# A change to a kernel

A Trainium2 kernel in raw Bass. Each change is traced through the code before it is run; then its result is given, and at the end why.

## The inputs

From the reference program:

~~~python
D_MODEL = 1024
BATCH = 1
SEQ = 256
DEPTH = 2
F32 = jnp.float32
RMS_EPS = 1e-6
NEG = -1e30
N_ATTN_HEADS = 8
ATTN_HEAD_DIM = 64
ATTN_WIDTH = N_ATTN_HEADS * ATTN_HEAD_DIM
REL_BUCKETS = 32
REL_MAX_DIST = 1024
SSD_HEADS = 24
SSD_HEAD_DIM = 64
SSD_INNER = SSD_HEADS * SSD_HEAD_DIM
SSD_GROUPS = 4
SSD_STATE = 128
SSD_CONV = 4
SSD_CHUNK = 128
SSD_XBC = SSD_INNER + 2 * SSD_GROUPS * SSD_STATE
SWA_KV_HEADS = 2
SWA_WINDOW = 128
SWA_BLOCK = 128
GDN_HEADS = 12
GDN_HEAD_DIM = 128
GDN_INNER = GDN_HEADS * GDN_HEAD_DIM
GDN_CONV = 4
GDN_CHUNK = 64
MOBA_BLOCK = 256
MOBA_TOPK = 3
MOBA_QBLOCK = 128
FFN_DIM = 2816
FFN_CONV = 3
MIX_WIDTH = SSD_INNER + ATTN_WIDTH
AB_SIZES = (SSD_INNER, SSD_XBC, SSD_HEADS, ATTN_WIDTH, SWA_KV_HEADS * ATTN_HEAD_DIM, SWA_KV_HEADS * ATTN_HEAD_DIM)
AB_COLS = sum(AB_SIZES)
AB_SPLITS = tuple(int(v) for v in np.cumsum(AB_SIZES)[:-1])
CD_COLS = sum(CD_SIZES)
CD_SPLITS = tuple(int(v) for v in np.cumsum(CD_SIZES)[:-1])
~~~

The reference program's inputs, by name, type and shape:

~~~text
x: float32 [1, 256, 1024]
c: float32 [1, 1024]
rel_bias: float32 [32, 8]
norm_w: float32 [2, 4, 1024]
ada_w: float32 [2, 1024, 6144]
ada_b: float32 [2, 6144]
ab_w_in: float32 [1, 1024, 4888]
ab_w_out: float32 [1, 2048, 1024]
ssd_conv_w: float32 [1, 4, 2560]
ssd_conv_b: float32 [1, 2560]
ssd_dt_bias: float32 [1, 24]
ssd_a_log: float32 [1, 24]
ssd_d: float32 [1, 24]
ssd_norm_w: float32 [1, 1536]
swa_sinks: float32 [1, 8]
cd_w_in: float32 [1, 1024, 7704]
cd_w_out: float32 [1, 2048, 1024]
gdn_conv_w: float32 [1, 4, 4608]
gdn_dt_bias: float32 [1, 12]
gdn_a_log: float32 [1, 12]
gdn_norm_w: float32 [1, 128]
ffn_w_up: float32 [2, 1024, 5632]
ffn_conv_w: float32 [2, 3, 5632]
ffn_conv_b: float32 [2, 5632]
ffn_w_down: float32 [2, 2816, 1024]
~~~

## The kernel

This version passes the check below. Parts that the changes do not touch are left out, as marked.

~~~python
from contextlib import ExitStack
import numpy as np
import concourse.bass as bass
from concourse import mybir
F32 = mybir.dt.float32
F32R = mybir.dt.float32r
ACT = mybir.ActivationFunctionType
ALU = mybir.AluOpType
AX = mybir.AxisListType
ds = bass.ds
P = 128
D_MODEL, SEQ = 1024, 256
# ... lines 13 to 20 left out
EPS_COL = 1e-6
XBC_T, ZT, GQ_T, MIX_T = 20, 12, 36, 16
def layout():
    parts, n = {}, 0
    for name, count in (("dt0", 1), ("conv0", XBC_T), ("q0", 4), ("k0", 1), ("v0", 1), ("z0", ZT), ("out0", MIX_T),
                        ("up0", 2 * FT), ("down0", FT), ("dt1", 1), ("conv1", GQ_T), ("q1", 4), ("k1", 4), ("v1", 4),
                        ("z1", ZT), ("out1", MIX_T), ("up1", 2 * FT), ("down1", FT)):
        parts[name] = (n, count)
        n += count
    return parts, n
PARTS, UNITS = layout()
ADA_UNITS = 2 * 6 * DT
ADA_QUADS = 13
# ... lines 34 to 40 stand in the diff
    PRM[_name] = PRM_COLS
    PRM_COLS += _rows
PRM_G = -(-PRM_COLS // P)
ROW = {"dt_bias0": 0, "a_log0": 24, "d": 48, "sinks": 72, "dt_bias1": 80, "a_log1": 92}
ROW_COLS = 104
LEVELS = 6
CST, CST_COLS = {}, 0
for _name, _n in (("ident", 128), ("ident_wrap", 64), ("ones", 128), ("triu", 128), ("triu_chunk", 128), ("same_chunk", 128),
                  ("reverse", 128), ("keep", 128), ("keep_chunk", 64), ("level", LEVELS * 64),
                  ("ident_chunk", 64), ("pick", 255), ("eps", 1)):
    CST[_name] = CST_COLS
    CST_COLS += _n
def constants():
# ... lines 54 to 85 left out
def build(nc, w_dram, ada_dram, x_dram, prm_dram, row_dram, cst_dram, bucket_dram, rel_dram, scratch, out_dram):
    with ExitStack() as ctx:
        sem = lambda name: ctx.enter_context(nc.semaphore(name))
        cursor = [-(-nc.sbuf_base // 32) * 32]
        def sb(name, shape, dt=F32, at=None):
            size = int(np.prod(shape[1:])) * 4
            off = cursor[0] if at is None else at
            t = nc.alloc_sbuf_tensor_at(name, [P] + list(shape[1:]), dt, offset=off)
            if at is None:
                cursor[0] += -(-size // 32) * 32
            return t
        def region(size):
            at = -(-cursor[0] // 32) * 32
            cursor[0] = at + size
            return at
        KB = 1024
# ... lines 102 to 105 left out
        w_hi = sb("w_hi", [P, 4, 4, P], F32R)
        w_lo = sb("w_lo", [P, 4, 4, P], F32R)
        cst = sb("cst", [P, CST_COLS])
        prm = sb("prm", [P, PRM_G * P])
        rows = sb("rows", [P, ROW_COLS])
        mods = sb("mods", [P, 2, 6, DT])
        gain = sb("gain", [P, 2, 4, DT])
        c_cols = sb("c_cols", [P, DT])
        small = sb("small", [P, 34, 48])
        at_hi, at_lo = region(22 * KB), region(22 * KB)
        a_hi = sb("a_hi", [P, 22, SEQ], F32R, at=at_hi)
        a_lo = sb("a_lo", [P, 22, SEQ], F32R, at=at_lo)
        arena = region(78 * KB)
# ... lines 119 to 124 stand in the diff
        ada_sum = sb("ada_sum", [P, 2, 4, P], at=extra + 8 * KB)
        assert cursor[0] <= nc.sbuf_usable_end, (cursor[0], nc.sbuf_usable_end)
        conv0 = sb("conv0", [P, XBC_T, SEQ], at=arena)
        conv1 = sb("conv1", [P, GQ_T, SEQ], at=arena)
        convs = (conv0, conv1)
        zs = sb("zs", [P, ZT, SEQ], at=arena + 36 * KB)
        y_junk = sb("y_junk", [P, NB, 2, 512], at=arena)
        x_junk = sb("x_junk", [P, NB, D_MODEL], at=arena)
        yr = sb("yr", [P, DT, SEQ], at=arena)
        yn = sb("yn", [P, NB, 2, 512], at=arena + 8 * KB)
        diag = sb("diag", [P, NB, P], at=arena + 22 * KB)
        g_low, g_high = (sb(f"g_rows{i}", [P, 2, 512], at=arena + at * KB) for i, at in enumerate((16, 64)))
        yg = sb("yg", [P, 2, SEQ], at=arena + 24 * KB)
# ... lines 138 to 185 left out
        PB = [ctx.enter_context(nc.psum_tensor(f"proj{i}", [P, 512], F32)) for i in range(4)]
        AB = [ctx.enter_context(nc.psum_tensor(f"acc{i}", [P, 512], F32)) for i in range(4)]
        BANKS = PB + AB
        ada_ps = AB[3]
# ... lines 190 to 193 left out
        acc = lambda k: AB[k // 2][:, (k % 2) * SEQ:(k % 2 + 1) * SEQ]
        y_bank = lambda a, b: AB[2 * b + a]
# ... lines 196 to 201 left out
        ada_rows_mm, ada_copied = sem("ada_rows_mm"), sem("ada_copied")
        ada_terms, ada_added, mods_read = sem("ada_terms"), sem("ada_added"), sem("mods_read")
        act_step, dve_step = sem("act_step"), sem("dve_step")
        rel_ones, prm_turned, prm_ready, c_ready = (sem(n) for n in ("rel_ones", "prm_turned", "prm_ready", "c_ready"))
        vec_mm, vec_copied, hankel_mm, bias_ready = (sem(n) for n in ("vec_mm", "vec_copied", "hankel_mm", "bias_ready"))
# ... lines 207 to 256 left out
        before = {n: max((m for m in freed if m < n and bank_id(m) == bank_id(n)), default=None) for n in freed}
# ... lines 258 to 261 left out
            span = 8 if name[:-1] == "down" else 4
            groups = 0 if name[:-1] == "out" else 1 if name[:-1] == "down" else max(cnt - 4, 0) // span
            if groups > 0:
                with e.Fori(0, groups) as g:
                    i = g * (span // 4)
                    for j in range(4, 4 + span):
                        step(4 * i + j, i, j)
            for k in range(min(4, cnt) + span * groups, cnt):
                step(k, 0, k)
        def w_half(n, a):
            s = (2 * n + a) % 4
            return w_hi[:, s], w_lo[:, s], raw[:, n % 4, 4 * a:4 * a + 4]
# ... lines 274 to 280 stand in the diff
        names = {}
        def S(name, a=0, n=48, p0=0, p1=P):
            names.setdefault(name, len(names))
            assert len(names) <= 34
            return small[p0:p1, names[name], a:a + n]
        NORM_AT = {"y_ms": 0, "y_part": 4, "y_rms": 6, "y_inv": 8, "x_ms": 10, "x_rms": 12, "x_inv": 14, "root_table": 16, "x_part": 17}
        M = lambda name, a, n: S("norm", NORM_AT[name] + a, n)
        def bc(ap, *shape):
            return ap.broadcast_to(list(shape))
        def one(ap):
            return ap.rearrange("p (a t) -> p a t", a=1)
        last_copy = {q: freed[PARTS[q][0] + PARTS[q][1] - 1][1] for q in ("k0", "v0", "z0", "k1", "v1", "z1")}
        O_BANK = (AB[3], PB[2])
        Y_BANK = (AB[2], AB[3], PB[2])
# ... lines 295 to 311 left out
        V_BANK = (PB[0], PB[1])
        OUT_STEPS = [(g, b) for g in range(GH // 4) for b in range(NB)]
        SCAN_O = (PB[1], AB[0], AB[1])
        row_half = lambda c: slice(c % 2 * GC, c % 2 * GC + GC)
        SCAN = [(c, g) for c in range(SEQ // GC) for g in range(GH // 4)]
        block = ctx.enter_context(nc.Block())
        @block.sync
        def _(sp):
            def load_w(n, i=0):
                if n >= 4:
                    sp.wait_ge(w_split, 8 * i + 2 * n - 6)
                sp.dma_start(raw[:, n % 4].rearrange("p (o a) b -> p o (a b)", o=1),
# ... lines 324 to 330 stand in the diff
                        sp.wait_ge(ada_rows_mm, (m - size) // 4 + 1)
                sp.dma_start(slot.rearrange("p o a b -> p o (a b)"), ada_dram[:, m:m + 1, :]).then_inc(ada_landed[m % 8], 16)
            def stream(n0, end):
                if end - n0 >= 4:
                    with sp.Fori(0, (end - n0) // 4) as i:
                        for j in range(4):
                            load_w(n0 + j, i)
                for n in range(n0 + (end - n0) // 4 * 4, end):
                    load_w(n)
            def hankel_load(v):
                src = bass.AP(tensor=scratch.tensor, offset=v * 384, ap=[[1, P], [768, AH], [1, SEQ]])
                sp.dma_start(hankels[v][:, :, :], src).then_inc(hankel_landed, 16)
            sp.dma_start(prm_rows[:, :, :], prm_dram).then_inc(in_landed[0], 16)
            sp.dma_start(cst[:, :], cst_dram).then_inc(in_landed[1], 16)
            for m in range(4):
                load_ada(m)
            sp.dma_start(x[:, :, :], x_dram).then_inc(in_landed[2], 16)
            for m in range(4, 8):
                load_ada(m)
            sp.dma_start(rows[:, :], row_dram.broadcast_to([P, ROW_COLS])).then_inc(in_landed[3], 16)
            sp.dma_start(bucket[0:33, :, :], bucket_dram).then_inc(in_landed[4], 16)
            sp.dma_start(rel[0:32, :], rel_dram).then_inc(in_landed[4], 16)
            for m in range(8, 16):
                load_ada(m)
            for n in range(4):
                load_w(n)
            sp.wait_ge(vec_copied, 1)
            sp.dma_start(scratch, bias_vec[0:AH, :, :]).then_inc(bias_vec_stored, 16)
            sp.wait_ge(bias_vec_stored, 16)
            hankel_load(0)
            n_q0, n_z0, n_out0, n_up0, n_down0, n_q1, n_out1, n_up1 = (
                PARTS[q][0] for q in ("q0", "z0", "out0", "up0", "down0", "q1", "out1", "up1"))
            stream(4, n_q0 + 2)
            for k in range(4):
                load_w(n_q0 + 2 + k)
# ... lines 366 to 383 stand in the diff
            for k in range(12):
                load_w(n_down0 + 4 + k)
                if k >= 4:
                    load_ada(56 + k)
            for k in range(8, 12):
                load_w(n_down0 + 8 + k)
                load_ada(60 + k)
            stream(n_down0 + 20, n_q1 - 20)
            sp.wait_ge(x_ready, 6)
            hankel_load(1)
            for m in range(72, 76):
                stream(n_q1 - 20 + 4 * (m - 72), n_q1 - 16 + 4 * (m - 72))
                load_ada(m)
            stream(n_q1 - 4, n_q1 + 4)
            for k in range(4, 8):
                load_w(n_q1 + k)
                load_ada(72 + k)
            stream(n_q1 + 8, n_out1 + 6)
            sp.wait_ge(c_o, 12)
# ... lines 403 to 405 left out
            for k in (0, 2, 4):
                load_ada(86 + k)
                load_ada(87 + k)
                load_w(n_out1 + 9 + k)
                load_w(n_out1 + 10 + k)
# ... lines 411 to 414 left out
            for q, (b, c) in enumerate(((0, slice(0, D_MODEL)), (1, slice(0, 512)), (1, slice(512, D_MODEL)))):
                sp.wait_ge(x_ready, 10 + q)
                sp.dma_start(out_dram[:, b, c], x[:, b, c]).then_inc(out_stored, 16)
            sp.wait_ge(out_stored, 48)
        @block.tensor
        def _(pe):
            def mm(out, a, b, start=True, stop=True):
                return pe.matmul(out, a, b, start=start, stop=stop, skip_group_check=True)
            def ada_quad(i):
                for m in range(4 * i, 4 * i + 4):
                    pe.wait_ge(ada_landed[m % 8], 16 * (m // 8 + 1))
                if i >= 2:
                    pe.wait_ge(ada_copied, i - 1)
                for k in range(8):
                    for j in range(4):
                        last = mm(quad_rows(i)[32 * j:32 * j + 32, :], bc(c_cols[:, k:k + 1], P, 32), ada_slots(4 * i + j)[0][:, 0, k],
                                  k == 0, k == 7)
                last.then_inc(ada_rows_mm, 1)
            def ada_turn(i):
                pe.wait_ge(ada_copied, i + 1)
                mm(PB[3][:, 4 * i:4 * i + 4], ada_rows[:, i % 2], cst[:, CST["ident"]:CST["ident"] + P:32]).then_inc(ada_added, 4)
# ... lines 436 to 469 left out
            def project(name, some=None, done=0):
                n0 = PARTS[name][0]
                def step(k, i, j):
                    if isinstance(k, int) and k < done:
                        return
                    n = n0 + j
                    if before[n] is not None:
                        s, at, per = freed[before[n]]
                        pe.wait_ge(s, 4 * per * i + at)
                    for a in range(2):
                        pe.wait_ge(w_split, 8 * i + 2 * n + a + 1)
                        hi, lo, _ = w_half(n, a)
                        for q in range(4):
                            t = 4 * a + q
                            for p_, (u, v) in enumerate(((hi, h_hi), (hi, h_lo), (lo, h_hi))):
                                last = mm(banks[n][:, 0:SEQ], u[:, q], v[:, t], t == 0 and p_ == 0, t == 7 and p_ == 2)
                        last.then_inc(w_used, 1)
                    if name[:-1] == "conv" and isinstance(k, int) and k == 1:
                        turn_dt(int(name[-1]))
                    ada_with(name, k)
                if some is None:
                    units(pe, name, step)
                else:
                    for k in some:
                        step(k, 0, k)
# ... lines 495 to 511 left out
            def accumulate(post, some):
                name = POSTS[post]
                n0, cnt = PARTS[name]
                for k in some:
# ... lines 516 to 518 left out
                    elif k >= 4:
# ... lines 520 to 562 left out
            def bias_tiles(layer):
                pe.wait_ge(hankel_landed, 16 * (layer + 1))
                for q in range(4):
                    last = mm(AB[q][:, :], C("reverse"), hankels[layer][:, 2 * q:2 * q + 2, :])
                last.then_inc(hankel_mm, 1)
            def attention(layer):
# ... lines 569 to 573 left out
                pe.wait_ge(copied, last_copy[f"k{layer}"])
                for h in range(AH):
                    p0, t = AD * (h % 2), h // 2
                    q_, k_ = att_q[p0:p0 + AD, t], att_k[p0:p0 + AD, t if layer else h // 4]
                    if h >= 3:
                        pe.wait_ge(s_biased, 2 * (n8 + h - 2))
                    mm(AB[h % 3][:, 0:SEQ], q_[:, P:2 * P], k_[:, 0:SEQ])
                    mm(AB[h % 3][:, SEQ:SEQ + P], q_[:, 0:P], k_[:, 0:P]).then_inc(s_scored, 1)
                    if layer == 0 and h == 2:
                        pe.wait_ge(v0_copied, 1)
                        for b in range(NB):
                            last = pe.transpose(banks[PARTS["v0"][0]][:, SEQ + b * P:SEQ + b * P + P], v_rows[:, b * P:b * P + P], C("ident"))
                        last.then_inc(v0_turned, 1)
# ... lines 587 to 594 stand in the diff
                    for m in range(6):
                        if m >= 4:
                            pe.wait_ge(v_copied, m - 3)
                        for q in range(4):
                            b, h = (4 * m + q) // GH, (4 * m + q) % GH
                            last = pe.transpose(AB[m % 4][:, q * P:q * P + P], conv1[:, 24 + h, b * P:b * P + P], C("ident"))
                        last.then_inc(v_turned, 1)
                    pe.wait_ge(v_copied, 6)
                pe.wait_ge(copied, last_copy[f"v{layer}"])
                def values(h):
                    p0, t = AD * (h % 2), h // 2
                    c0 = AD * (h if layer else h // 4)
                    o, pt = O_BANK[t % 2][p0:p0 + AD], probs_t[:, h % 2]
                    pe.wait_ge(s_copied, n8 + h + 1)
                    if t >= 2:
                        pe.wait_ge(s_ready, 4 * layer + t - 1)
                    mm(o[:, 0:P], att_v[:, 0, c0:c0 + AD], pt[:, 2 * P:3 * P])
                    mm(o[:, P:2 * P], att_v[:, 0, c0:c0 + AD], pt[:, 0:P], True, False)
                    mm(o[:, P:2 * P], att_v[:, 1, c0:c0 + AD], pt[:, P:2 * P], False, True).then_inc(s_out, 1)
                for h in range(AH):
                    pe.wait_ge(s_norm, n8 + h + 1)
                    if h >= 3:
                        pe.wait_ge(s_copied, n8 + h - 2)
                    for b in range(3):
                        last = pe.transpose(AB[h % 3][:, b * P:b * P + P], scores[:, h, b * P:b * P + P], C("ident"))
# ... lines 620 to 625 stand in the diff
                b, h0 = n // 6, 4 * (n % 6)
                pe.wait_ge(d_mmat, n + 1)
                if n >= 3:
                    pe.wait_ge(d_y, n - 2)
                for q in range(4):
                    h = h0 + q
                    p0 = SSD_P * (h % 2)
                    o, f = Y_BANK[n % 3][p0:p0 + SSD_P, (q // 2) * P:(q // 2 + 1) * P], slice(SSD_P * h, SSD_P * h + SSD_P)
                    last = mm(o, xs_tok[:, b, f], mmat[:, n % 2, q], True, b == 0)
                    if b:
                        last = mm(o, h_in[:, f], cexp[:, n % 2, q], False, True)
                last.then_inc(d_y_mm, 1)
            def ssd():
                pe.wait_ge(conv_done, XBC_T)
                def item(m):
                    if m >= 4:
                        pe.wait_ge(d_item, m - 3)
                    return AB[m % 4]
                for m in range(7):
                    bank = item(m)
                    for q in range(4):
                        t, b = 4 * (m % 3) + q, m // 3
# ... lines 648 to 654 stand in the diff
                        t = slice(b * P, b * P + P)
                        last = mm(bank[:, g * P:g * P + P], conv0[:, 12 + g, t], conv0[:, 16 + g, t])
                    last.then_inc(d_item_mm, 1)
                pe.wait_ge(gate_ready, 1)
# ... lines 659 to 666 stand in the diff
                pe.wait_ge(d_cum, 1)
                pe.wait_ge(d_item, 13)
                for n in range(12):
                    b, h0 = n // 6, 4 * (n % 6)
                    if n >= 2:
                        pe.wait_ge(d_decay, n - 1)
                    for q in range(4):
# ... lines 674 to 686 stand in the diff
                pe.wait_ge(d_y, 12)
                def group_sums(g):
                    pe.wait_ge(d_sq, g + 1)
                    for k in range(3):
                        for q in range(4):
                            last = mm(PB[2][32 * q:32 * q + 32, 64 * g:64 * g + 64], C("ones", 0, 32), y_sq[:, g, k, 64 * q:64 * q + 64],
                                      k == 0, k == 2)
                    last.then_inc(d_sum, 1)
                accumulate(0, (0,))
                group_sums(0)
                accumulate(0, (1,))
                for g in range(1, SSD_G):
                    group_sums(g)
# ... lines 700 to 717 left out
            def unit_lengths():
                pe.wait_ge(n_inv, 1)
                pe.wait_ge(bias_ready, 2)
                for n in range(12):
                    if n >= 4:
                        pe.wait_ge(n_unit, n - 3)
                    for q in range(2):
                        last = spread_rows(AB[n % 4][:, q * SEQ:q * SEQ + SEQ], S("l2_inv", 4 * n + 2 * q, 2))
# ... lines 726 to 732 left out
            def gdn():
# ... lines 734 to 741 left out
                for n in range(6):
                    if n >= 4:
                        pe.wait_ge(k_copied, n - 3)
                    for q in range(4):
                        b, h = (4 * n + q) // GH, (4 * n + q) % GH
                        last = pe.transpose(AB[n % 4][:, q * P:q * P + P], conv1[:, 12 + h, b * P:b * P + P], C("ident"))
                    last.then_inc(k_turned, 1)
                pe.wait_ge(k_copied, 6)
                for m in range(3):
                    for w, rhs in ((0, 12), (1, 0)):
# ... lines 752 to 754 left out
                        for q in range(8):
                            b, h = (8 * m + q) // GH, (8 * m + q) % GH
                            for j in range(2):
                                t = slice(b * P + j * GC, b * P + j * GC + GC)
                                last = mm(AB[bank % 4][j * GC:j * GC + GC, q * GC:q * GC + GC], conv1[:, 12 + h, t],
# ... lines 760 to 764 left out
                for lv in range(LEVELS):
                    for m in range(3):
# ... lines 767 to 769 left out
                        else:
                            pe.wait_ge(g_gram, 3)
                            project("z1", some=((0, 1), (2,), (3,))[m])
# ... lines 773 to 777 left out
                    for m in range(3):
                        at = 3 * (lv - 1) + m + 1
                        if at + 4 <= ZT:
                            project("z1", some=(at + 3,))
# ... lines 782 to 857 left out
            for i in range(4):
                ada_quad(i)
                if i:
                    ada_turn(i - 1)
# ... lines 862 to 869 left out
            ada_turn(3)
            pe.wait_ge(vec_copied, 1)
            project_first(PARTS["dt0"][0], 0)
            project("conv0")
            bias_tiles(0)
            pe.wait_ge(conv_taps, 3 * XBC_T)
            project("q0")
            project("k0")
            project("v0")
# ... lines 879 to 885 left out
            project("up0", done=1)
# ... lines 887 to 891 left out
            project("conv1")
            bias_tiles(1)
            pe.wait_ge(conv_taps, 3 * (XBC_T + GQ_T))
            for k in range(4):
                project("q1", some=(k,))
                lengths(2 * k)
                lengths(2 * k + 1)
            for k in range(4):
                project("k1", some=(k,))
# ... lines 901 to 911 left out
            project("up1", done=1)
            accumulate(3, range(FT))
        @block.scalar
        def _(act):
# ... lines 916 to 920 left out
            def ada_copy(i):
                act.wait_ge(ada_rows_mm, i + 1)
                if i >= 2:
                    act.wait_ge(ada_added, 4 * i - 4)
                act.activation(ada_rows[:, i % 2], quad_rows(i), ACT.Copy).then_inc(ada_copied, 1)
# ... lines 926 to 934 left out
            def stream(name, before=None, after=None, some=None):
                n0, cnt = PARTS[name]
                def step(k, i, j):
                    n = n0 + j
                    if name in POSTS:
                        if isinstance(k, int) and k == cnt - 1:
                            return
                        round_half(n + 2, 0, i)
                        round_half(n + 2, 1, i)
                        if isinstance(k, int) and k == (11 if cnt == MIX_T else 17):
                            gain_rows(POSTS.index(name))
                        return
                    round_half(n + 2, 0, i)
                    if before is not None:
                        act.wait_ge(w_used, 8 * i + 2 * n + 2)
                        act.nop(nofuse=True)
                        before(k, i, j, banks[n][:, 0:SEQ])
                    round_half(n + 2, 1, i)
                    if after is not None and j:
                        after(k - 1, i, j - 1)
                if some is None:
                    units(act, name, step)
                else:
                    for k in some:
                        step(k, 0, k)
                if after is not None:
                    after(cnt - 1, 0, cnt - 1)
# ... lines 962 to 1047 left out
                    else:
                        act.wait_ge(h_scaled, 4 * norm + k // 4 * 2 + k % 2 + 1)
                        act.activation(h_hi[:, k], yr[:, k], ACT.Copy).then_inc(h_rounded, 1)
                if norm == 0:
                    round_half(1, 0)
                    round_half(1, 1)
            def attention(layer):
                n8 = AH * layer
                if layer:
                    stream("v1", some=(0, 1))
                act.wait_ge(s_max, layer + 1)
                for h in range(AH):
                    act.activation(scores[:, h, 0:SEQ], scores[:, h, 0:SEQ], ACT.Exp, bias=S("neg_max", h, 1),
# ... lines 1061 to 1070 stand in the diff
                    stream("v1", some=(2, 3))
                    act.wait_ge(w_used, 2 * (PARTS["v1"][0] + 4))
                    for b in range(NB):
                        act.activation(att_v[:, b], V_BANK[b][:, :], ACT.Copy).then_inc(copied, 2)
                    for m in range(6):
                        act.wait_ge(v_turned, m + 1)
                        b, h = 4 * m // GH, 4 * m % GH
                        act.activation(v_tok[:, b, h:h + 4].rearrange("p a b -> p (a b)"), AB[m % 4][:, :], ACT.Copy).then_inc(v_copied, 1)
                for h in range(AH):
                    act.wait_ge(s_turned, n8 + h + 1)
                    if h >= 2:
                        act.wait_ge(s_out, n8 + h - 1)
# ... lines 1083 to 1088 stand in the diff
                act.activation(a_hi[:, 18 + t], O_BANK[t % 2][:, 0:SEQ], ACT.Copy).then_inc(s_rounded, 1)
            def gates(layer):
                n = 48 if layer == 0 else 24
                heads = (SSD_H, GH)[layer]
                act.wait_ge(gate_abs, layer + 1)
                act.activation(S("e", 0, n), S("abs", 0, n), ACT.Exp, scale=-1.0).then_inc(gate_exp, 1)
                act.activation(S("a", 0, heads), rows[:, ROW[f"a_log{layer}"]:ROW[f"a_log{layer}"] + heads], ACT.Exp).then_inc(gate_exp, 1)
                act.activation(S("be", 0, 24), S("bx", 0, 24), ACT.Exp, scale=-1.0).then_inc(gate_exp, 1)
                act.wait_ge(gate_ln, layer + 1)
                act.activation(S("ln", 0, n), S("u", 0, n), ACT.Ln).then_inc(gate_exp, 1)
            def copy_z(k, i, j, ps):
                act.activation(zs[:, k], ps, ACT.Copy).then_inc(copied, 1)
            def z_to_silu(k, i, j, ps):
                act.activation(zs[:, k], ps, ACT.Silu).then_inc(copied, 1)
            def silu_z():
                act.wait_ge(copied, last_copy["z0"])
                for g in range(4):
                    act.activation(zs[:, 3 * g:3 * g + 3], zs[:, 3 * g:3 * g + 3], ACT.Silu).then_inc(z_silu, 1)
            def ssd():
                flat = lambda ap: ap.rearrange("p a b -> p (a b)")
                def item(m, dst, width=512):
                    act.wait_ge(d_item_mm, m + 1)
                    act.activation(dst, AB[m % 4][:, 0:width], ACT.Copy).then_inc(d_item, 1)
                gates(0)
# ... lines 1113 to 1124 stand in the diff
                    act.wait_ge(d_diff, n + 1)
                    if n >= 6:
# ... lines 1127 to 1136 stand in the diff
                    act.activation(y_sq[:, g], y_ssd[:, 3 * g:3 * g + 3], ACT.Square).then_inc(d_sq, 1)
                    if g == 1:
                        stream("out0", some=(0,))
                stream("out0", some=(1,))
                act.wait_ge(d_sum, SSD_G)
                act.activation(group_rms[:, :], PB[2][:, 0:256], ACT.Sqrt, bias=EPS, scale=1.0 / 384).then_inc(d_root, 1)
                for g in range(SSD_G):
                    stream("out0", some=(2 + g,))
                    act.wait_ge(d_mix, g + 1)
                    act.activation(a_hi[:, 3 * g:3 * g + 3], y_mix[:, 3 * g:3 * g + 3], ACT.Copy).then_inc(d_rounded, 1)
            def square(n):
                if n >= 3:
                    act.wait_ge(n_sum, n - 2)
# ... lines 1150 to 1218 left out
            def mixer(layer):
                stream(f"dt{layer}", lambda k, i, j, ps: act.activation(dt_rows[:, :], ps, ACT.Copy).then_inc(dt_copied, 1))
                conv(layer)
                for q in range(4):
                    if q == 0:
                        act.wait_ge(hankel_mm, layer + 1)
                        if layer == 0:
                            act.wait_ge(bias_vec_stored, 16)
                    last = act.activation(bias[:, 2 * q:2 * q + 2].rearrange("p a b -> p (a b)"), AB[q][:, :], ACT.Copy)
# ... lines 1228 to 1257 left out
            ada_copy(0)
            mean_squares(0)
            for i in range(1, 4):
                ada_copy(i)
# ... lines 1262 to 1276 left out
        def _(dve):
# ... lines 1278 to 1303 left out
            def stream(name, work=None, after=None, some=None):
                n0, cnt = PARTS[name]
                def step(k, i, j):
                    n = n0 + j
                    halves = [lambda a=a: split_half(n + 2, a, i) for a in range(2)]
                    if name in POSTS and isinstance(k, int) and k == cnt - 1:
                        late_gains(name)
                        return
                    if name in ADA_WITH and not k_tail(name, k):
                        if name == "down0":
                            m, t = ADA_WITH[name] + j // 4 * 4, 2 * (j % 4)
                            ada_term(m, t, i)
                            halves.pop(0)()
                            ada_term(m, t + 1, i)
                            halves.pop(0)()
                            return
                        m, t = ADA_WITH[name] + j // 2 * 2 - 2 * (name[:-1] == "out"), 4 * (j % 2)
                        ada_term(m, t, i)
                        halves.pop(0)()
                        ada_term(m, t + 1, i)
                        halves.pop(0)()
                        ada_term(m, t + 2, i)
                        ada_term(m, t + 3, i)
                    if work is not None:
                        work(k, i, j, banks[n][:, 0:SEQ], halves)
                    for half in halves:
                        half()
                    if name == "down1" and isinstance(k, int) and k == 3:
                        read_mods(92, 96, PB[2])
                        make_gain(1, 3, 6)
                    if after is not None and j:
                        after(k - 1, i, j - 1)
                if some is None:
                    units(dve, name, step)
                else:
                    for k in some:
                        step(k, 0, k)
                if after is not None:
                    after(cnt - 1, 0, cnt - 1)
# ... lines 1343 to 1406 left out
            def late_gains(name):
# ... lines 1408 to 1411 left out
                elif name == "out1":
# ... lines 1413 to 1469 left out
            def attention(layer):
# ... lines 1471 to 1473 left out
                dve.wait_ge(bias_ready, layer + 1)
                for h in range(AH):
                    dve.wait_ge(s_scored, n8 + h + 1)
                    dve.tensor_tensor_reduce(scores[:, h, 0:SEQ], AB[h % 3][:, 0:SEQ], bias[:, h], 1.0, -3e38, ALU.add, ALU.max,
                                             S("max", h, 1)).then_inc(s_biased, 1)
                    dve.tensor_tensor_reduce(scores[:, h, SEQ:384], AB[h % 3][:, SEQ:384], bias[:, h, P:SEQ], 1.0, -3e38, ALU.add, ALU.max,
                                             S("max", 8 + h, 1)).then_inc(s_biased, 1)
                dve.wait_ge(s_biased, 2 * (n8 + AH))
                sink = bc(rows[:, ROW["sinks"]:ROW["sinks"] + 8].rearrange("p (a b) -> p a b", a=1), P, 2, 8)
                two = lambda t: S(t, 0, 16).rearrange("p (a b) -> p a b", a=2)
                if layer == 0:
                    link(dve.tensor_tensor(two("max"), two("max"), sink, ALU.max))
# ... lines 1486 to 1492 stand in the diff
                if layer == 0:
                    link(dve.tensor_tensor(S("prob_sum", 0, 16), S("prob_sum", 0, 16), S("sink_exp", 0, 16), ALU.add))
                link(dve.reciprocal(S("inv_sum", 0, 16), S("prob_sum", 0, 16)))
# ... lines 1496 to 1504 stand in the diff
                if layer == 0:
                    link(dve.memset(S("bx", 0, 24), 0.0))
                dve.tensor_scalar(S("relu", 0, n), S("dtx", 0, n), 0.0, None, ALU.max).then_inc(gate_abs, 1)
                dve.wait_ge(gate_exp, 4 * layer + 3)
                link(dve.tensor_scalar(S("u", 0, n), S("e", 0, n), 1.0, None, ALU.add))
                link(dve.tensor_scalar(S("um", 0, n), S("u", 0, n), -1.0, None, ALU.add))
                dve.tensor_scalar(S("be1", 0, 24), S("be", 0, 24), 1.0, None, ALU.add).then_inc(gate_ln, 1)
                link(dve.tensor_tensor(S("um", 0, n), S("e", 0, n), S("um", 0, n), ALU.subtract))
                link(dve.reciprocal(S("ur", 0, n), S("u", 0, n)))
                dve.wait_ge(gate_ln, layer + 1)
                link(dve.reciprocal(S("beta", 0, 24), S("be1", 0, 24)))
                link(dve.tensor_tensor(S("um", 0, n), S("um", 0, n), S("ur", 0, n), ALU.mult))
# ... lines 1517 to 1522 left out
            def ssd():
                gates(0)
                dve.wait_ge(in_landed[3], 16)
                for half in range(2):
                    r = slice(half * 64, half * 64 + 64)
                    link(dve.tensor_copy(S("d", 0, 12, half * 64, half * 64 + 64), rows[r, ROW["d"] + half:ROW["d"] + 24:2]))
                dve.wait_ge(d_cum_mm, 1)
                link(dve.tensor_copy(S("cum", 0, 48), PB[2][:, 0:48]))
                dve.tensor_tensor(S("tail", 0, 24), PB[2][:, 48:72], S("cum", 0, 24), ALU.subtract).then_inc(d_cum, 1)
                dve.wait_ge(d_tail, 1)
                link(dve.tensor_tensor(S("tail", 0, 24), S("tail", 0, 24), S("dt", 0, 24), ALU.mult))
                dve.wait_ge(d_item, 3)
# ... lines 1535 to 1541 stand in the diff
                    for q in range(4):
                        last = dve.scalar_tensor_tensor(lmat[:, n % 2, q], AB[n % 2][:, q * P:q * P + P], S("cum", 24 * b + h0 + q, 1),
                                                        C("keep"), ALU.subtract, ALU.min)
                    last.then_inc(d_diff, 1)
                def weights(n):
                    b, h0 = n // 6, 4 * (n % 6)
                    dve.wait_ge(d_decay, n + 1)
                    if n >= 2:
                        dve.wait_ge(d_y_mm, n - 1)
                    for q in range(4):
                        h = h0 + q
                        if b:
                            dve.tensor_tensor(cexp[:, n % 2, q], cexp[:, n % 2, q], conv0[:, 16 + h // HPG, P:2 * P], ALU.mult)
                        last = dve.scalar_tensor_tensor(mmat[:, n % 2, q], lmat[:, n % 2, q], S("dt", 24 * b + h, 1), cb[:, b, h // HPG],
                                                        ALU.mult, ALU.mult)
                    last.then_inc(d_mmat, 1)
                def outputs(n):
                    b, t0 = n // 6, 2 * (n % 6)
                    dve.wait_ge(d_y_mm, n + 1)
                    for q in range(2):
                        c = slice(b * P, b * P + P)
                        last = dve.scalar_tensor_tensor(y_ssd[:, t0 + q, c], conv0[:, t0 + q, c], S("d", t0 + q, 1),
                                                        Y_BANK[n % 3][:, q * P:q * P + P], ALU.mult, ALU.add)
# ... lines 1565 to 1572 stand in the diff
                    if n:
                        outputs(n - 1)
                outputs(11)
                dve.wait_ge(d_y, 12)
                for g in range(SSD_G):
                    t = slice(3 * g, 3 * g + 3)
                    dve.wait_ge(z_silu, g + 1)
                    dve.tensor_tensor(y_ssd[:, t], y_ssd[:, t], zs[:, t], ALU.mult).then_inc(d_gated, 1)
                stream("out0", some=(0,))
                dve.wait_ge(d_root, 1)
                dve.reciprocal(group_inv[:, :], group_rms[:, :]).then_inc(d_inv, 1)
                stream("out0", some=(1,))
                for g in range(SSD_G):
# ... lines 1586 to 1596 left out
            def lengths():
                gates(1)
                for n in range(12):
                    dve.wait_ge(n_spread, n + 1)
                    t = conv1[:, 2 * n:2 * n + 2]
                    dve.tensor_tensor(t, t, AB[n % 4][:, :].rearrange("p (a t) -> p a t", a=2), ALU.mult).then_inc(n_unit, 1)
# ... lines 1603 to 1607 left out
            def gdn():
# ... lines 1609 to 1619 left out
                for n in range(6):
                    dve.wait_ge(k_turned, n + 1)
                    b, h = 4 * n // GH, 4 * n % GH
                    dve.tensor_tensor(k_tok[:, b, h:h + 4], AB[n % 4][:, :].rearrange("p (a d) -> p a d", a=4),
# ... lines 1624 to 1632 left out
                for m in range(3):
# ... lines 1634 to 1636 left out
                    link(dve.tensor_tensor(sys_t[:, s8], three(AB[2 * m % 4]), dec[:, s8], ALU.mult))
# ... lines 1638 to 1640 left out
                    dve.tensor_tensor(attn_t[:, s8], three(AB[(2 * m + 1) % 4]), dec[:, s8], ALU.mult).then_inc(g_gram, 1)
# ... lines 1642 to 1842 left out
        both = np.stack([unit_columns(w, 0, FT), unit_columns(w, FT * P, FT)], axis=2)
# ... lines 1844 to 1868 left out
~~~

## The check

Each version is built for the chip and then run in the instruction-level simulator with its race detector on. The run must end, and the outputs must be finite and agree with the reference within bounds. A version can fail by a data race, a semaphore race, a deadlock, NaN or inf, wrong values, a read of memory that it has not written, or a refusal by the build. The simulator fills memory that was never written with NaN and refuses most reads of bytes that still belong to an earlier tile.

## Change 1, to the kernel above

~~~diff
--- before.py
+++ after.py
@@ -34,7 +34,8 @@
 ADA_WITH = {"down0": 52, "q1": 72, "k1": 76, "out1": 80, "down1": 92}
 ADA_GROUPS = [range(m, m + 4) for m in range(52, 72, 4)] + [range(m, m + 2) for m in range(72, ADA_UNITS, 2)]
 ADA_SUMMED = range(4 * ADA_QUADS, ADA_UNITS)
-ADA_RINGS = {range(0, 16): 8, range(16, 28): 4, range(28, 52): 4, range(52, 72): 8, range(72, 80): 4, range(80, 92): 6, range(92, 96): 8}
+ADA_MID = (*range(20, 24), *range(28, 32))
+ADA_RINGS = {range(0, 16): 8, range(16, 36): 4, range(36, 52): 4, range(52, 72): 8, range(72, 80): 4, range(80, 92): 6, range(92, 96): 8}
 PRM, PRM_COLS = {}, 0
 for _name, _rows in (("c", 8), ("ada_b", 96), ("norm", 64), ("conv0_w", 80), ("conv0_b", 20), ("ssd_norm", 12),
                      ("conv1_w", 144), ("gdn_norm", 1), ("up_w", 264), ("up_b", 88)):
@@ -119,6 +120,7 @@
         extra = region(12 * KB)
         ada_rows = sb("ada_rows", [P, 2, P], at=extra)
         ada_first = sb("ada_first", [P, 4, 8, P], at=arena + 62 * KB)
+        ada_mid = sb("ada_mid", [P, 4, 8, P], at=arena + 20 * KB)
         ada_ssd = sb("ada_ssd", [P, 4, 8, P], at=at_hi)
         ada_long = sb("ada_long", [P, 8, 8, P], at=arena + 30 * KB)
         ada_out1 = sb("ada_out1", [P, 6, 8, P], at=arena + 12 * KB)
@@ -274,7 +276,7 @@
         def ada_slots(m, count=1):
             units_ = next(q for q in ADA_RINGS if m in q)
             size = ADA_RINGS[units_]
-            ring = ada_long if size == 8 else ada_out1 if size == 6 else ada_ssd if units_[0] == 28 else ada_first
+            ring = ada_long if size == 8 else ada_out1 if size == 6 else ada_ssd if units_[0] == 36 else ada_mid if m in ADA_MID else ada_first
             return ring[:, m % size:m % size + count], size
         quad_rows = lambda i: (PB[2 - i % 2] if i < 4 else PB[3])[:, P * (i % 2 + 1):P * (i % 2 + 2)]
         ada_group = lambda m: next(p for p, q in enumerate(ADA_GROUPS) if m in q)
@@ -324,7 +326,9 @@
                              w_dram[:, ds(4 * i + n, 1), :]).then_inc(w_landed[n % 4], 16)
             def load_ada(m):
                 slot, size = ada_slots(m)
-                if any(m in q and m - size in q for q in ADA_RINGS):
+                if 24 <= m < 36:
+                    sp.wait_ge(ada_rows_mm, m // 4 - 1)
+                elif any(m in q and m - size in q for q in ADA_RINGS) and not 16 <= m < 24:
                     if m - size in ADA_SUMMED:
                         sp.wait_ge(ada_terms, 8 * ada_group(m - size) + 8)
                     else:
@@ -366,18 +370,18 @@
                 load_ada(16 + k)
             load_w(n_z0)
             load_w(n_z0 + 1)
-            for k in range(2):
+            sp.wait_ge(hankel_mm, 1)
+            for k in range(4):
                 for m in range(20 + 4 * k, 24 + 4 * k):
                     load_ada(m)
                 load_w(n_z0 + 2 + k)
-            load_w(n_z0 + 4)
             sp.wait_ge(s_ready, 4)
-            for k in range(6):
-                for m in range(28 + 4 * k, 32 + 4 * k):
+            for k in range(4):
+                for m in range(36 + 4 * k, 40 + 4 * k):
                     load_ada(m)
-                load_w(n_z0 + 5 + 2 * k)
                 load_w(n_z0 + 6 + 2 * k)
-            stream(n_z0 + 17, n_up0 + 4)
+                load_w(n_z0 + 7 + 2 * k)
+            stream(n_z0 + 14, n_up0 + 4)
             for m in range(52, 60):
                 load_ada(m)
             stream(n_up0 + 4, n_down0 + 4)
@@ -587,8 +591,10 @@
                 if layer == 0:
                     for i in range(3):
                         ada_quad(4 + i)
+                        if i:
+                            ada_turn(3 + i)
                         project("z0", some=(i,))
-                        ada_turn(4 + i)
+                    ada_turn(6)
                 else:
                     project_values((2, 3))
                     pe.wait_ge(s_biased, 32)
@@ -620,6 +626,11 @@
                     last.then_inc(s_turned, 1)
                     if h:
                         values(h - 1)
+                    if layer == 0 and h == 3:
+                        ada_quad(7)
+                    if layer == 0 and h == 5:
+                        project("z0", some=(3,))
+                        ada_turn(7)
                 values(AH - 1)
                 pe.wait_ge(s_ready, 4 * (layer + 1))
             def ssd_outputs(n):
@@ -648,7 +659,7 @@
                         src = conv0[:, t, b * P:b * P + P] if m < 6 else conv0[:, 12 + q, 0:P]
                         last = pe.transpose(bank[:, q * P:q * P + P], src, C("ident"))
                     last.then_inc(d_item_mm, 1)
-                ada_quad(7)
+                ada_quad(8)
                 for b in range(NB):
                     bank = item(7 + b)
                     for g in range(SSD_G):
@@ -659,8 +670,8 @@
                 for b in range(NB):
                     mm(PB[2][:, 24 * b:24 * b + 24], C("triu"), S("da", 24 * b, 24))
                 mm(PB[2][:, 48:72], C("ones"), S("da", 0, 24)).then_inc(d_cum_mm, 1)
-                project("z0", some=(3,))
-                ada_turn(7)
+                project("z0", some=(4,))
+                ada_turn(8)
                 pe.wait_ge(d_xd, 1)
                 for g in range(SSD_G):
                     mm(item(9 + g)[:, 0:384], b_tok[:, g], xd[:, 384 * g:384 * g + 384]).then_inc(d_item_mm, 1)
@@ -674,13 +685,12 @@
                         col = S("da", 24 * b + h0 + q, 1)
                         last = mm(AB[n % 2][:, q * P:q * P + P], bc(col, P, P), C("triu"))
                     last.then_inc(d_decay_mm, 1)
-                    if n < 8:
-                        project("z0", some=(4 + n,))
-                    if n % 2:
-                        if n < 11:
-                            ada_quad(8 + n // 2)
-                    elif n:
-                        ada_turn(7 + n // 2)
+                    if n < 7:
+                        project("z0", some=(5 + n,))
+                    if n % 2 and n < 8:
+                        ada_quad(9 + n // 2)
+                    elif n in (2, 4, 6, 8):
+                        ada_turn(8 + n // 2)
                     if n:
                         ssd_outputs(n - 1)
                 ssd_outputs(11)
@@ -1061,10 +1071,14 @@
                                    accum_out=S("prob_sum", h, 1)).then_inc(s_exp, 1)
                     act.activation(scores[:, h, SEQ:384], scores[:, h, SEQ:384], ACT.Exp, bias=S("neg_max", 8 + h, 1),
                                    accum_out=S("prob_sum", 8 + h, 1)).then_inc(s_exp, 1)
+                    if layer == 0 and h == 2:
+                        ada_copy(4)
+                    if layer == 0 and h == 4:
+                        stream("z0", copy_z, some=(0,))
                 if layer == 0:
                     act.activation(S("sink_exp", 0, 16), S("sink_exp", 0, 16), ACT.Exp).then_inc(s_exp, 1)
                 if layer == 0:
-                    for i in range(3):
+                    for i in (1, 2):
                         ada_copy(4 + i)
                         stream("z0", copy_z, some=(i,))
                 else:
@@ -1083,6 +1097,10 @@
                     act.activation(probs_t[:, h % 2], AB[h % 3][:, 0:384], ACT.Copy).then_inc(s_copied, 1)
                     if h % 2 == 1 and h >= 3:
                         attention_out(layer, h // 2 - 1)
+                    if layer == 0 and h == 4:
+                        ada_copy(7)
+                    if layer == 0 and h == 5:
+                        stream("z0", copy_z, some=(3,))
                 attention_out(layer, 3)
             def attention_out(layer, t):
                 act.wait_ge(s_out, AH * layer + 2 * t + 2)
@@ -1113,12 +1131,12 @@
                 for m in range(6):
                     item(m, xs_tok[:, m // 3, 512 * (m % 3):512 * (m % 3) + 512])
                 item(6, flat(b_tok[:, :, :]))
-                ada_copy(7)
+                ada_copy(8)
                 for b in range(NB):
                     item(7 + b, flat(cb[:, b]))
                 act.wait_ge(d_cum, 1)
                 act.activation(S("tail", 0, 24), S("tail", 0, 24), ACT.Exp).then_inc(d_tail, 1)
-                stream("z0", copy_z, some=(3,))
+                stream("z0", copy_z, some=(4,))
                 for g in range(SSD_G):
                     item(9 + g, h_in[:, 384 * g:384 * g + 384], 384)
                 for n in range(12):
@@ -1127,10 +1145,10 @@
                         act.wait_ge(d_y_mm, n - 1)
                         act.activation(flat(cexp[:, n % 2]), AB[n % 2][:, :], ACT.Exp)
                     act.activation(flat(lmat[:, n % 2]), flat(lmat[:, n % 2]), ACT.Exp).then_inc(d_decay, 1)
-                    if n < 8:
-                        stream("z0", copy_z, some=(4 + n,))
-                    if n % 2 and n < 11:
-                        ada_copy(8 + n // 2)
+                    if n < 7:
+                        stream("z0", copy_z, some=(5 + n,))
+                    if n % 2 and n < 8:
+                        ada_copy(9 + n // 2)
                 silu_z()
                 for g in range(SSD_G):
                     act.wait_ge(d_gated, g + 1)
@@ -1486,7 +1504,7 @@
                     dve.tensor_tensor(two("sink_exp"), sink, two("max"), ALU.subtract)
                 dve.tensor_scalar(S("neg_max", 0, 16), S("max", 0, 16), -1.0, None, ALU.mult).then_inc(s_max, 1)
                 if layer == 0:
-                    stream("z0", some=(0, 1, 2))
+                    stream("z0", some=(0,))
                 else:
                     stream("v1", some=(2, 3))
                 dve.wait_ge(s_exp, 17 if layer == 0 else 17 + 16)
@@ -1496,9 +1514,13 @@
                 for h in range(AH):
                     dve.tensor_scalar(scores[:, h, 0:SEQ], scores[:, h, 0:SEQ], S("inv_sum", h, 1), None, ALU.mult)
                     dve.tensor_scalar(scores[:, h, SEQ:384], scores[:, h, SEQ:384], S("inv_sum", 8 + h, 1), None, ALU.mult).then_inc(s_norm, 1)
+                    if layer == 0 and h in (3, 7):
+                        stream("z0", some=(1 + h // 4,))
                 for t in range(4):
                     dve.wait_ge(s_rounded, 4 * layer + t + 1)
                     dve.tensor_tensor(a_lo[:, 18 + t], O_BANK[t % 2][:, 0:SEQ], a_hi[:, 18 + t].bitcast(F32), ALU.subtract).then_inc(s_ready, 1)
+                    if layer == 0 and t == 1:
+                        stream("z0", some=(3,))
             def gates(layer):
                 n, heads = (48, SSD_H) if layer == 0 else (24, GH)
                 link(dve.scalar_tensor_tensor(S("abs", 0, n), S("dtx", 0, n), -1.0, S("dtx", 0, n), ALU.mult, ALU.max))
@@ -1535,7 +1557,7 @@
                 dve.tensor_tensor(xd[:, :].rearrange("p (h d) -> p h d", h=24), xs_tok[:, 0].rearrange("p (h d) -> p h d", h=24),
                                   bc(S("tail", 0, 24).rearrange("p (h d) -> p h d", d=1), P, 24, 64), ALU.mult).then_inc(d_xd, 1)
                 dve.wait_ge(d_item, 9)
-                stream("z0", some=(3,))
+                stream("z0", some=(4,))
                 def diff(n):
                     b, h0 = n // 6, 4 * (n % 6)
                     dve.wait_ge(d_decay_mm, n + 1)
@@ -1565,8 +1587,8 @@
                     last.then_inc(d_y, 1)
                 diff(0)
                 for n in range(12):
-                    if n < 8:
-                        stream("z0", some=(4 + n,))
+                    if n < 7:
+                        stream("z0", some=(5 + n,))
                     if n < 11:
                         diff(n + 1)
                     weights(n)
~~~

### Trace

1. Hunks in order.
 - `ADA_RINGS`: units 16-35 become one ring of size 4, 36-51 another; `ADA_MID` holds 20-23 and 28-31.
 - `ada_mid`: new buffer, 16 KB at `arena + 20 * KB`.
 - `ada_slots`: selects `ada_ssd` from unit 36, `ada_mid` for `ADA_MID`, otherwise `ada_first`.
 - `load_ada`: new wait on `ada_rows_mm` for 24-35.
 - sync queue: a `hankel_mm` wait, and the order of ada units 20-51 against z0 weights.
 - tensor attention: quads 4-6 and turns 4-6 reordered; quad 7, z0 unit 3 and turn 7 added in the head loop.
 - tensor ssd: indices of quads, turns and z0 shifted by one.
 - scalar attention: `ada_copy(4)`, `ada_copy(7)` and z0 copies moved; ssd indices shifted.
 - vector attention and ssd: z0 split calls spread out.

2. Slot reuse. Do loads overwrite slots still in use? Unit 24 goes to `ada_first` slot 0 over unit 16; the wait is `m // 4 - 1` = 5, which is quad 4 finished. Unit 28 waits for 6 (quad 5, units 20-23 in `ada_mid`). Unit 32 waits for 7 (quad 6, units 24-27). Unit 40 takes the else branch with (40-4)//4+1 = 10, quad 9; unit 48 waits for 12, quad 11. Each wait names the last reader of the slot, so slot reuse closes.

3. What else occupies arena 20-36 KB and 62-78 KB? `conv0` is 20 tiles of 1 KB, so it ends at 20 KB; `zs` starts at 36 KB. Tiles of attention and ssd stand in lines 138-185, left out, so their overlap with `ada_mid` and `ada_first` cannot be settled. The wait `sp.wait_ge(hankel_mm, 1)` shows one earlier tenant being drained.

4. Weight loads. z0 starts at unit 1+20+4+1+1 = 27. The queue loads 27, 28, then 29-32 in the first loop, 33-40 in the second, and `stream(n_z0 + 14, ...)` continues at 41. None is skipped or repeated. Ada units run 20-35, then 36-51, ending with quad 12.

5. Can the sync order hang? Unit 29 follows ada 20-23, which need only `hankel_mm`; that comes from `bias_tiles(0)`, ahead of q0. `load_w(29)` needs `w_split` 52, the splits of unit 25. Unit 30 follows ada 24-27, which need quad 4; quad 4 needs units 16-19 and `ada_copied` 3. Unit 32 follows quad 6. `s_ready` 4 needs the vector engine to pass its z0 (3) split of unit 32, already loaded by then. No cycle appears here.

6. Can the three compute queues hang? The scalar engine at h=4 of the exponentials waits for `w_used` 56, from z0 unit 27. The tensor engine projects 27 after quad 4, with splits made two units earlier. The vector engine splits 29 before it waits for `s_exp`; unit 29 can then be projected, and 30 is split at h=3 of the scaling. The tensor engine needs 30 at its h=5. `ada_copy(7)` at scalar h=4 needs quad 7 from tensor h=3 and `ada_added` 24, turns 0-5, already issued. `values(6)` needs `s_ready` 2, which precedes the vector split at t=1. Unit 32 is rounded at scalar h=5, after unit 30 is used. The chain ends.

7. Z0 indices: attention takes 0-3, ssd 4, then `5 + n` for n=0..6 gives 5-11, on all three queues. Quads in the ssd loop: n=1,3,5,7 give 9-12; turns at n=2,4,6,8 give 9-12. Copies give 9-12. Counts agree.

8. Ada rows in PSUM. `quad_rows(i)` for i >= 4 is `PB[3][:, P * (i % 2 + 1):...]`: quad 4 writes columns 128-255 and quad 5 writes 256-383 of the same 2 KB bank, on all four 32-partition strips. `ada_turn(i)` also writes `PB[3][:, 4 * i:4 * i + 4]`. So only ordering separates the tensor engine from `ada_copy`, which reads `PB[3]` on the scalar engine.

9. Did the previous order give that ordering? It ran quad 4, project z0 (0), `ada_turn(4)`, quad 5. The turn starts with `pe.wait_ge(ada_copied, i + 1)`, so `ada_copied` had to reach 5 before quad 5 wrote the bank. In the new loop, i=1 runs `ada_quad(5)` first and then `ada_turn(4)`.

10. Does quad 5's own wait cover it? `if i >= 2: pe.wait_ge(ada_copied, i - 1)` asks for 4, which is copy 3. Copy 4 brings 5. The other quad wait is `ada_landed` for units 20-23, and the sync queue loads those without any wait on copy 4.

11. Does the project between quad 4 and quad 5 cover it? Unit 27 needs `w_split` 55 and 56, split in step 25 before attention, and the release of its bank by an earlier unit. The scalar engine issues `ada_copy(4)` only after `s_max` and the exponentials of heads 0-2. Its own gate is `ada_rows_mm` 5 plus `ada_added` 12. Nothing makes quad 5 follow that copy, and the copy does not wait for quad 5. The accesses to `PB[3]` are unordered both ways.

12. Are disjoint columns enough? The Trainium skill's page on PSUM says that two engines on one bank and 32-partition quadrant at the same time collide even at disjoint columns, and that the hardware does not arbitrate. The startup quads escape because `quad_rows` alternates `PB[2]` and `PB[1]` for i < 4, so quad 1 may run during copy 0. Quads 4 and 5 have no such alternation.

13. The same pattern repeats. Quad 6 waits for `ada_copied` 5, and `ada_turn(4)` before it asks for the same; `ada_copy(5)` brings 6. So quad 6 can write while copy 5 reads. `ada_turn(4)` and copy 5 are also unordered: copy 5 asks only for `ada_rows_mm` 6 and `ada_added` 16, turns 0-3.

14. Later quads: quad 7 follows `ada_turn(6)`, which waits for `ada_copied` 7; quad 8 follows turn 7; quads 9-12 each follow the turn before. Those are serial.

15. Weighing. Slot waits, weight order and liveness close on the printed lines; arena overlap stays undecided. What remains open on every schedule is `ada_quad(5)` and `ada_quad(6)` writing `PB[3]` with no semaphore order against `ada_copy(4)` and `ada_copy(5)` reading it. The forecast is a race report of a PSUM bank conflict in layer 0 attention.

Verdict before the run: it fails with a data race (chance of passing: 10 in 100).

### Result

The version failed with a data race.

~~~text
PsumBankConflict: PSUM bank conflict (core 0): PE WRITE(proj3) and the earlier Activation READ(proj3) both use PSUM bank 3, partitions 0-31, and nothing orders them: the earlier instruction is Activation instruction #141 and engine PE is only synchronized with Activation instructions through #133.
Prior Instruction I-7160 : ACT Activation wait:S[ada_added]>=12 out=[dt.float32@ada_rows_64_set:[[256, 128], [1, 128]]] in=[dt.float32@proj3_set+128:[[512, 128], [1, 128]], 0, 1, 0] func=ActivationFunctionType.Copy  update:S[ada_copied]++1
Current Instruction I-1607 :  PE Matmult wait:S[ada_copied]>=4 out=[dt.float32@proj3_set+256:[[512, 32], [1, 128]]] in=[dt.float32@ada_mid_66_set:[[4096, 128], [1, 128]], dt.float32@c_cols_60_set:[[8, 128], [0, 32]]] start_tensor_calc=True stop_tensor_calc=False tile_size=(128, 32) tile_position=(0, 0) 
~~~

## Trying a fix

Steps 9 to 11 already name this fault, and step 13 its repeat. The PE write at proj3_set+256 is quad 5, released by ada_copied>=4; the Activation read at proj3_set+128, waiting for ada_added>=12, is ada_copy(4). A repair must make quads 5 and 6 follow copies 4 and 5, so each turn goes ahead of the next quad.

~~~diff
--- before.py
+++ after.py
@@ -591,7 +591,7 @@
                 if layer == 0:
                     for i in range(3):
-                        ada_quad(4 + i)
                         if i:
                             ada_turn(3 + i)
+                        ada_quad(4 + i)
                         project("z0", some=(i,))
                     ada_turn(6)
~~~

Turn 4 now waits for ada_copied 5 before quad 5 writes PB[3], and turn 5 waits for 6 before quad 6; copies 5 and 6 also follow those turns through ada_rows_mm. No cycle appears: copy 4 needs only quad 4, turn 2 and the early exponentials, and copy 5 precedes z0 unit 1 on the scalar queue. Counts stay unchanged. The remaining risk is that ada_mid or the longer-lived ada_first overlaps left-out arena tiles, a fault the first one could have hidden. Chance of passing: 72 in 100.

The patched version passed the check.

The pass confirms that `ada_turn(4)` and `ada_turn(5)` ahead of quads 5 and 6 suffice and that the rest of the change runs; it does not test the quad 6 repeat alone, and the patched version was not run on a chip. The patch cures the fault and restores the kernel's earlier order in one hunk, giving up the later turns. "A repair must make" is too strong: separate banks for neighbouring quads, both apart from the `PB[3]` that the turns write, would also keep the accesses apart. The printed lines do not show whether such banks are free there.

## Why change 1 failed

The rule comes from the PSUM page of the Trainium skill: two engines in one bank and 32-partition quadrant at once collide, disjoint columns included. Before the change, the wait at the head of `ada_turn(4 + i)` stood between each quad's copy and the next quad. A chip would be harmed when they overlap: an error status, and mostly wrong data for the reader.

The trace in hindsight. The trace's forecast was right. Steps 9 to 12 decided it, and they hold: the moved turn, the wait for 4, and one bank with disjoint columns.

Step 3 left arena overlap open because of left-out lines, and its reading that the `hankel_mm` wait drains a tenant is a guess; printed tiles such as `diag`, `yg`, `conv1` and the first 6 KB of `ada_long` also lie in that range. The pass of the patched version, with the same layout, settles that doubt for the simulator, and the liveness of the attention and ssd queues there.

Step 13's second fault (quad 6, and `ada_turn(4)`, against copy 5) recounts correctly but was not run by itself. The patched version lacks it: turn 4 comes before quad 5, for which copy 5 waits, and turn 5 waits for copy 5 before quad 6. Steps 13 to 15 miss one more pair, and the list of open accesses in step 15 leaves out the turns: the change issues `ada_turn(5)` after quad 6, and copy 6 asks only for `ada_rows_mm` 7 and `ada_added` 20, turns 0-4, so that turn's write to `PB[3]` is unordered against copy 6. In the patched version turn 5 comes before quad 6, for which copy 6 waits.

To carry over. When a change moves a consumer behind the next producer on the same engine, check which wait went with it and whether the remaining wait still covers the other engine's last access to the same PSUM bank, even at disjoint columns.
